# A change to a kernel

A Trainium2 kernel in raw Bass. Each change is traced through the code before it is run; then its result is given, and at the end why.

## The inputs

From the reference program:

~~~python
D_MODEL = 1024
BATCH = 1
SEQ = 512
DEPTH = 2
DEC_BATCH = 8
DEC_SEQ = 1
PAST_LEN = 256
PAGE_SIZE = 128
N_SUB = 3
POOL_WINDOWS = (2, 4, 8, 16)
POOL_GROUPS = 4
POOL_GROUP_DIM = D_MODEL // 16
POOL_WIDTH = POOL_GROUPS * POOL_GROUP_DIM
POOL_STATE = max(POOL_WINDOWS) - 1
HGRN_HEADS = 4
HGRN_K = 128
HGRN_V = D_MODEL // 16
HGRN_F_WIDTH = HGRN_HEADS * HGRN_K
HGRN_I_WIDTH = HGRN_HEADS * HGRN_V
HGRN_CHUNK = 64
F_FLOOR = 1e-30
N_HEADS = 8
N_KV_HEADS = 2
HEAD_DIM = 64
GROUP = N_HEADS // N_KV_HEADS
ATTN_WIDTH = N_HEADS * HEAD_DIM
KV_WIDTH = N_KV_HEADS * HEAD_DIM
IDX_HEADS = 4
IDX_DIM = 64
TOPK_MAX = 256
Q_BLOCK = 128
ROPE_THETA = 10000.0
ATTN_SCALE = HEAD_DIM ** -0.5
IDX_SCALE = (IDX_DIM * IDX_HEADS) ** -0.5
NEG_BIG = -1e30
N_BRANCH = 3
D_FF = 2816
EPS = 1e-6
IN_WIDTH = sum(IN_SPLITS)
kernel_name = 'hybrid_pool_hgrn2_dsa_macaron_step'
~~~

The reference program's inputs, by name, type and shape:

~~~text
x_prompt: float32 [1, 512, 1024]
x_sample: float32 [8, 1, 1024]
c_prompt: float32 [1, 1024]
c_sample: float32 [8, 1024]
cache_k: float32 [2, 20, 128, 2, 64]
cache_v: float32 [2, 20, 128, 2, 64]
cache_ki: float32 [2, 20, 128, 64]
page_table: int32 [8, 2]
state_pool: float32 [2, 8, 15, 256]
state_hgrn: float32 [2, 8, 4, 128, 64]
ada_w: float32 [2, 1024, 9216]
ada_b: float32 [2, 9216]
norm_g: float32 [2, 3, 1024]
ffn_wg: float32 [2, 2, 1024, 2816]
ffn_wu: float32 [2, 2, 1024, 2816]
ffn_wd: float32 [2, 2, 2816, 1024]
w_in: float32 [2, 1024, 5956]
pool_w: float32 [2, 4, 64, 64]
pool_scale: float32 [2, 256]
hgrn_lb: float32 [2, 512]
hgrn_onorm: float32 [2, 64]
q_norm: float32 [2, 64]
k_norm: float32 [2, 64]
w_ba: float32 [2, 256, 1024]
w_bb: float32 [2, 256, 1024]
w_bc: float32 [2, 512, 1024]
w_out: float32 [2, 1024, 1024]
~~~

## The kernel

This version passes the check below. Parts that the changes do not touch are left out, as marked.

~~~python
import numpy as np
import concourse.bass as bass
from concourse import mybir
from contextlib import ExitStack
F32 = mybir.dt.float32
F32R = mybir.dt.float32r
U32 = mybir.dt.uint32
I32 = mybir.dt.int32
ACT = mybir.ActivationFunctionType
ALU = mybir.AluOpType
AX = mybir.AxisListType
P = 128
DEPTH = 2
D_MODEL = 1024
KT = D_MODEL // P
SEQ = 512
NB = 8
COLS = SEQ + NB
HALF = COLS // 2
# ... lines 20 to 26 left out
N_SUB = 3
# ... lines 28 to 30 left out
HH, HK, HV = 4, 128, 64
# ... lines 32 to 48 left out
SPLIT_PIECE = 512
SLOT = 2048
ROT = 15
CC = 1 + NB
# ... lines 53 to 62 left out
for _name, _n, _ in SEGMENTS:
# ... lines 64 to 66 left out
USED = {name: used for name, _, used in SEGMENTS}
SLOTS = {name: n for name, n, _ in SEGMENTS}
ADA_CHUNKS = 4
ADA_N = 384
ADA_SLOTS = 2 * KT
# ... lines 72 to 82 stand in the diff
                          ("pc", 2, 2), ("out", 4, 1)] + ffn_stages(1)
STREAM0, LOADS0, STREAM_SLOTS, PIECES, _at, _loads = {}, {}, {}, {}, 0, 0
# ... lines 85 to 91 left out
for _name, _, _ in STREAM:
# ... lines 93 to 126 left out
    for stage, first, per in (("q0", 0, 2), ("ga1", 4, 4), ("q1", 20, 2), ("gc", 24, 4)):
# ... lines 128 to 134 left out
        stage, slot, place = fill_place(i)
# ... lines 136 to 154 left out
    if stage[0] in "qp":
        return 8 * (s + 1)
    return (s + 1) * (2 if stage[:2] == "do" else 4)
PIECE = 4 * P
SUM_2, ROW_11, SUM_1, SUM_3, ROW_22, ROW_12, SUM_4 = range(7)
KIND, PAIR, PLACE, FREE, EARLY = {}, {}, {}, {}, {}
SUMS_BEFORE, CASTS_BEFORE, LOWS_BEFORE, UPS_BEFORE = {}, {}, {}, {}
def plan_places():
    last, sums, casts, lows, ups = {}, 0, 0, 0, 0
    for l in range(DEPTH):
        for stage, slots, _ in STREAM:
# ... lines 166 to 179 left out
            for slot, kind in enumerate(kinds):
# ... lines 181 to 191 left out
                else:
# ... lines 193 to 197 left out
                    done = [("early", early + 1 + order.index(piece)) if piece in order else None
                            for piece in (SUM_2, ROW_11, SUM_1, SUM_3)]
                    done[2] = ("main", main + 1)
                    done += [("main", main + 2), ("main", main + 3), ("main", main + 4)]
                    last.update(dict(zip(at, done)))
# ... lines 203 to 209 stand in the diff
              (0, "down00", 7, range(28, 32)), (0, "up01", 3, range(32, 36)), (0, "up01", 6, range(36, 40)),
              (0, "down01", 4, range(40, 44)), (0, "up02", 2, range(44, 48)),
# ... lines 212 to 239 left out
    for sub, steps in ADA_GAPS.items():
# ... lines 241 to 251 left out
    pieces, at = [], 0
# ... lines 253 to 275 left out
def x_updates(sub):
    return X_TILES * (sub // N_SUB) + (0, PARTS * KT, (PARTS + 1) * KT)[sub % N_SUB]
# ... lines 278 to 285 stand in the diff
        keys += [(l, "pooled", c) for c in (0, 1, 2)]
        keys += [(l, "ya", c, h) for c in (0, 1) for h in (0, 1)]
        for hd in range(HH):
            keys.append((l, "level", hd, LEVELS[0]))
            if hd > 0:
                keys.append((l, "o", hd - 1))
# ... lines 292 to 356 left out
def build(nc, d):
    ctx = ExitStack()
    with ctx:
# ... lines 360 to 370 left out
        h_hi = sb("h_hi", [P, KT, SEQ + P], F32R)
        h_lo_at = cursor[0]
        h_lo = sb("h_lo", [P, KT, SEQ + P], F32R)
        raw = [sb(f"raw{j}", [P, SLOT]) for j in range(2)]
        w_hi = [sb(f"w_hi{j}", [P, SLOT], F32R) for j in range(2)]
        w_lo = [sb(f"w_lo{j}", [P, SLOT], F32R) for j in range(2)]
        ada_row = sb("ada_row", [P, ADA_COLS])
        mod = [sb(f"mod{j}", [P, 24, CC]) for j in range(N_SUB)]
        ada_select = sb("ada_select", [P, ADA_CHUNKS, CC])
        ada_b = sb("ada_b", [P, DEPTH * N_SUB, 24])
        norm_g = sb("norm_g", [P, DEPTH * N_SUB, KT])
        cond = sb("cond", [P, KT, CC])
        ident = sb("ident", [P, P])
        ones = sb("ones", [P, P])
        lb = sb("lb", [P, DEPTH, HH])
        lb_rest = sb("lb_rest", [P, DEPTH, HH])
        lb_tmp = sb("lb_tmp", [P, 4, HH])
# ... lines 388 to 395 left out
        sqrt_warm = sb("sqrt_warm", [P, 1])
        silu_warm = sb("silu_warm", [P, 1])
        eps = sb("eps", [P, 1])
        h_s = sb("h_s", [P, KT, NB])
        base = cursor[0]
        def area(name, shape, at, dt=F32):
# ... lines 402 to 422 left out
        sq_sum = area("sq_sum", [P, COLS], 56480)
        scaled = area("scaled", [P, KT, SEQ], 16640)
        t_tmp = [area(f"t_tmp{j}", [P, 4, HALF], 4160 * (j + 1)) for j in range(3)]
        sq_last = area("sq_last", [P, COLS], 33280)
        root = area("root", [P, COLS], 35360)
        sq = [area("sq0", [P, COLS], 54400), area("sq1", [P, COLS], 35360)]
# ... lines 429 to 510 left out
        mrg_lo = area("mrg_lo", [P, KT, COLS], 77792, F32R)
# ... lines 512 to 517 stand in the diff
            if branch == 1 or n < 4:
                return gate_e[:, 4 + n % 4]
            return gate_y[:, n - 4]
        bank = [ctx.enter_context(nc.psum_tensor(f"bank{b}", [P, 512], F32)) for b in range(8)]
        ada_bank = bank[7]
# ... lines 523 to 528 left out
        w_loaded = [sem(f"w_loaded{j}") for j in range(2)]
        head_split = [sem(f"head_split{j}") for j in range(2)]
        w_split = [sem(f"w_split{j}") for j in range(2)]
        ada_loaded = [sem(f"ada_loaded{j}") for j in range(ADA_RING + 10 + ADA_HIGH + ADA_SPARE)]
        ada_used = sem("ada_used")
        ada_taken0 = sem("ada_taken0")
        ada_row_ready = sem("ada_row_ready")
        ada_turned = sem("ada_turned")
        ada_taken = sem("ada_taken")
        main_full = sem("main_full")
        early_full = sem("early_full")
        piece_cast = sem("piece_cast")
# ... lines 541 to 554 left out
        lb_exp = sem("lb_exp")
        x_updated = sem("x_updated")
        tile_squared = sem("tile_squared")
        squares_added = sem("squares_added")
        last_squared = sem("last_squared")
        root_ready = sem("root_ready")
        ms_ready = sem("ms_ready")
        scaled_ready = sem("scaled_ready")
        h_hi_ready = sem("h_hi_ready")
        h_lo_ready = sem("h_lo_ready")
# ... lines 565 to 615 left out
        def main_unit(l, stage, n=0):
# ... lines 617 to 624 left out
        def wait_side(eng, *key):
            n, b, _ = side_unit(*key)
            eng.wait_ge(side_full, n + 1)
            return bank[4 + b], side_taken[b]
        def wait_side_taken(eng, *key):
            n, b, use = side_unit(*key)
            eng.wait_ge(side_taken[b], use + 1)
        def main_use(l, stage, r=0):
            return (LAYER_MAIN * l + MAIN0[stage]) // 4 + r
        def slot_use(l, stage, r=0):
            return (LAYER_STREAM * l + STREAM0[stage]) // 2 + r
        def slot_loads(l, stage, r=0):
            return 16 * (LAYER_LOADS * l + LOADS0[stage] + PIECES[stage] * (r + 1))
# ... lines 638 to 641 left out
        def pair_cols(l, stage, slot):
            return slice(2 * PIECE * PAIR[(l, stage, slot)], 2 * PIECE * (PAIR[(l, stage, slot)] + 1))
# ... lines 644 to 646 left out
        def up_bank(hf):
            return bank[2 * hf][:, 0:HALF]
        def gate_bank(hf):
            return bank[2 * hf + 1][:, 0:HALF]
# ... lines 651 to 661 left out
            def link(self, ins):
                ins.then_inc(self.sem, 1)
                self.n += 1
                self.eng.wait_ge(self.sem, self.n + self.extra)
# ... lines 666 to 723 left out
        def _(sp):
            sp.dma_start(cond[:], d["cond"]).then_inc(cond_loaded, 16)
            def load_ada(n):
                kind, i = ada_buffer(n)
                sub, part, k = n // KT // ADA_PARTS, n // KT % ADA_PARTS, n % KT
                if ada_previous(n) is not None:
                    sp.wait_ge(ada_used, ada_previous(n) + 1)
                for half_, first, at, count in ada_pieces(n):
                    if ada_in_rows(n):
                        rows, row = (ada_low, 2 * i) if i < ADA_LOW else (ada_high, 2 * (i - 10))
                        dst = rows[:, row + at // SEQ, at % SEQ:at % SEQ + count]
                    else:
                        tile = ada_tile(kind, i)
                        dst = tile[:].rearrange("p a n -> p (a n)")[:, at:at + count]
                    sp.dma_start(dst, d["ada"][sub * ADA_SLOTS + half_ * KT + k, :, first:first + count])\
# ... lines 739 to 746 stand in the diff
                    before = (l, stage.replace("down", "up"), UP[int(stage[5])] + slot - 2) if stage[0] == "d" else None
                if before is not None and kind_of(*before) == "S":
                    sp.wait_ge(sum_split, 4 * (SUMS_BEFORE[before] + 1))
            def load_w(l, stage, r, j):
# ... lines 751 to 753 left out
                sp.dma_start(raw[j][:, 0:n],
                             d["w"][bass.ds(l * LAYER_SLOTS + SLOT0[stage] + 2 * r + j, 1), :, 0:n]
                             .rearrange("o p n -> p (o n)")).then_inc(w_loaded[j], 16)
            def load_mix(l, slot):
# ... lines 758 to 761 left out
                sp.dma_start(raw[j][:], d["w"][l * LAYER_SLOTS + MIX_SOURCE[MIX[slot]]]).then_inc(w_loaded[j], 16)
            def load_gates(l, stage, slot, tiles):
# ... lines 764 to 767 left out
                for i, (branch, n) in enumerate(tiles):
                    source, at = divmod(3 * n + branch, 2)
                    sp.dma_start(raw[j][:, i * KT * P:(i + 1) * KT * P],
                                 d["w"][l * LAYER_SLOTS + GATE_SOURCE[source], :, at * KT * P:(at + 1) * KT * P])                      .then_inc(w_loaded[j], 16)
            def load_yab(l, stage, slot):
                j, first = slot % 2, 2 * (stage == "q1")
                sp.wait_ge(w_split[j], slot_use(l, stage, slot // 2) + PRIMED)
                sp.dma_start(raw[j][:, 0:KT * P].rearrange("p (t n) -> p t n", t=2),
                             d["w"][l * LAYER_SLOTS + BRANCH_SOURCE[first + slot]]
                             .rearrange("p (t n) -> p t n", t=2)[:, :, 0:KT * P // 2]).then_inc(w_loaded[j], 16)
            def load_yc(l, slot):
                j = slot % 2
                sp.wait_ge(w_split[j], slot_use(l, "pc", slot // 2) + PRIMED)
                for i in range(2):
                    sp.dma_start(raw[j][:, i * KT * P:(i + 1) * KT * P].rearrange("p (t n) -> p t n", t=2),
# ... lines 783 to 789 stand in the diff
            pages = [sp.value_load(page_ids[0:1, n:n + 1], min_val=0, max_val=d["cache_k"].shape[1] - 1)
# ... lines 791 to 852 left out
        def _(pool):
# ... lines 854 to 859 left out
            def split(l, stage, r, j):
                n = COLUMNS[stage]
                pool.wait_ge(head_split[j], slot_use(l, stage, r) + 1)
                for first in range(0, n, SPLIT_PIECE):
                    cols = slice(first, min(n, first + SPLIT_PIECE))
# ... lines 865 to 867 left out
            def low(l, stage, slot, piece, semaphore):
                src = raw[slot % 2][:, {ROW_11: 2, ROW_22: 1, ROW_12: 3}[piece] * PIECE:][:, 0:PIECE]
                pool.tensor_tensor(place(w_lo, l, stage, slot, piece), src,
                                   place(w_hi, l, stage, slot, piece).bitcast(F32), ALU.subtract).then_inc(semaphore, 1)
            def direct_low(l, stage, slot, buf):
# ... lines 873 to 877 left out
                for i in range(2):
                    cols = slice(at + i * PIECE, at + (i + 1) * PIECE)
# ... lines 880 to 883 left out
            def up_split(l, stage, slot):
                casts = CASTS_BEFORE[(l, stage, slot)]
                if kind_of(l, stage, slot) == "S":
                    pool.wait_ge(piece_cast, casts + 2)
                    low(l, stage, slot, ROW_11, piece_split)
                    pool.wait_ge(piece_cast, casts + 5)
                    low(l, stage, slot, ROW_22, piece_split)
                    pool.wait_ge(piece_cast, casts + 6)
                    low(l, stage, slot, ROW_12, w_split[slot % 2])
                    return
                for buf in range(2):
                    direct_low(l, stage, slot, buf)
            def add_square(sub, k):
                pool.wait_ge(tile_squared, (KT - 1) * sub + k + 1)
                if k > 1:
                    pool.wait_ge(squares_added, ADDED * sub + k - 1)
                pool.tensor_tensor(sq_sum[:], sq_sum[:], sq[k % 2][:], ALU.add).then_inc(squares_added, 1)
            def first_mix(l):
                pool.wait_ge(head_split[0], slot_use(l, "mix") + 1)
                for first in range(0, SLOT, SPLIT_PIECE):
                    if first == SLOT // 2:
                        pool.wait_ge(x_updated, x_updates(N_SUB * l + 1))
                    cols = slice(first, first + SPLIT_PIECE)
# ... lines 907 to 909 left out
            def last_stage(l, stage, slots, sub):
# ... lines 911 to 917 left out
                if sub % N_SUB == 1:
                    add_square(sub, KT - 2)
                    first_mix(l)
                    pool.wait_ge(h_lo_ready, 9 * (sub + 1))
# ... lines 922 to 929 left out
                else:
                    add_square(sub, KT - 4)
                    add_square(sub, KT - 3)
                    direct_low(*up, 1, 0)
                    add_square(sub, KT - 2)
# ... lines 935 to 946 stand in the diff
                    if sub == N_SUB * l or sub == N_SUB * DEPTH:
                        first = 2 if stage == "mix" else 0
                        with pool.Fori(first // 2, slots // 2) as r:
# ... lines 950 to 954 left out
        def _(act):
# ... lines 956 to 966 left out
            load_sp(onorm[:], d["hgrn_onorm"].partition_broadcast(P)).then_inc(const_loaded, 16)
# ... lines 968 to 975 stand in the diff
                    act.wait_ge(main_full, filled)
                n = COLUMNS[stage]
                s.copy(w_hi[j][:, 0:n], raw[j][:, 0:n]).then_inc(head_split[j], 1)
# ... lines 979 to 981 left out
            def cast(l, stage, slot, piece):
                if slot == STREAM_SLOTS[stage]:
                    if piece == ROW_11:
                        down_head(l, stage.replace("up", "down"), 0)
                    if piece == SUM_4:
                        down_head(l, stage.replace("up", "down"), 1)
                    return
                key, j = (l, stage, slot), slot % 2
                loaded = slot_loads(l, stage, slot // 2)
                if kind_of(*key) == "D":
                    if piece not in (SUM_1, SUM_4):
                        return
                    buf = int(piece == SUM_4)
                    act.wait_ge(w_loaded[j], loaded)
                    wait_place(FREE[key][2 * buf])
                    wait_place(FREE[key][2 * buf + 1])
                    s.copy(w_hi[buf][:, pair_cols(*key)], raw[j][:, 2 * buf * PIECE:2 * (buf + 1) * PIECE])\
                     .then_inc(head_split[j] if buf else piece_cast, 1)
                    return
                wait_place(FREE[key][piece])
                if piece in (SUM_1, SUM_2, SUM_3, SUM_4):
                    made = {SUM_1: 1, SUM_2: 2, SUM_3: 3, SUM_4: 4}[piece]
                    act.wait_ge(sum_made, 4 * SUMS_BEFORE[key] + made)
                else:
                    act.wait_ge(w_loaded[j], loaded)
                src = {SUM_1: sum1[:], SUM_2: sum2[:]}.get(piece)
                if src is None:
                    at = {SUM_3: 0, ROW_22: 1, ROW_11: 2, SUM_4: 2, ROW_12: 3}[piece]
                    src = raw[j][:, at * PIECE:(at + 1) * PIECE]
                s.copy(place(w_hi, *key, piece), src).then_inc(head_split[j] if piece == SUM_4 else piece_cast, 1)
# ... lines 1012 to 1039 left out
            def last_stage(l, stage, sub, first, per):
                slots = STREAM_SLOTS[stage]
                tiles = KT // slots
# ... lines 1043 to 1066 left out
            def square(sub, k):
                if sub == 0:
                    act.wait_ge(x_loaded, 32)
                else:
                    act.wait_ge(x_updated, x_updates(sub) - KT + k + 1)
                if k > 2:
                    act.wait_ge(squares_added, ADDED * sub + k - 2)
                s.activation(sq[k % 2][:] if k else sq_sum[:], x[:, k, :], ACT.Square).then_inc(tile_squared, 1)
            def last_square(sub):
                if sub == 0:
                    act.wait_ge(x_loaded, 32)
                else:
                    act.wait_ge(x_updated, x_updates(sub))
                s.activation(sq_last[:], x[:, KT - 1, :], ACT.Square).then_inc(last_squared, 1)
# ... lines 1081 to 1085 left out
            def ffn_up(l, stage):
                tiles, f = STREAM_SLOTS[stage], int(stage[2])
                start = stage[3] == "0"
                for slot in range(tiles):
# ... lines 1090 to 1093 left out
                    square = kind_of(*key) == "D"
                    def silu(hf):
# ... lines 1096 to 1100 left out
                        s.activation(silu_g[:, hf, :], gate_bank(hf), ACT.Silu).then_inc(main_taken[2 * hf + 1], 1)
                    def high(hf):
                        act.wait_ge(prod_ready, count + hf + 1)
                        s.copy(mid_hi[:, slot, half(hf)], up_bank(hf)).then_inc(mid_hi_ready, 1)
                    if start and slot == 0:
                        silu(0)
                        silu(1)
                        if N_SUB * l + 2 * f > 0:
                            act.wait_ge(ada_used, ADA_GAPS[N_SUB * l + 2 * f][-1] + 1)
                        else:
                            act.wait_ge(ada_used, ADA_FIRST)
# ... lines 1112 to 1123 stand in the diff
                    elif square:
                        if start and slot == 2:
                            t_head(l, f, 3)
                        cast(l, stage, slot + 1, SUM_2)
                        cast(l, stage, slot + 1, ROW_11)
# ... lines 1129 to 1137 left out
                    else:
                        act.wait_ge(early_full, early(key, ROW_11))
                        s.copy(p1[:], up_bank(0)).then_inc(p1_copied, 1)
# ... lines 1141 to 1144 left out
                        cast(l, stage, slot + 1, SUM_3)
                        silu(0)
                        cast(l, stage, slot + 1, ROW_22)
                        cast(l, stage, slot + 1, ROW_12)
# ... lines 1149 to 1170 stand in the diff
                if sub in (1, 3, 4):
# ... lines 1172 to 1192 stand in the diff
                    act.wait_ge(ada_used, ADA_GAPS[sub][-1] + 1)
                    mixer_loads(l)
                    act.wait_ge(h_lo_ready, 9 * (sub + 1))
# ... lines 1196 to 1208 left out
            def token_unit(l, name, u):
# ... lines 1210 to 1212 left out
                if u == 0:
                    for a in range(4):
                        src = bank[unit % 4][32 * a:32 * a + NB, 0:HD]
                        cols = slice(a * HD, (a + 1) * HD)
# ... lines 1217 to 1552 left out
        def _(dve):
            v = nc.vector
            steps = Chain(dve, vector_step)
            link = steps.link
            def bc(ap, shape):
# ... lines 1558 to 1563 stand in the diff
            v.tensor_tensor(lb_tmp[:, 1], lb[:, 1], lb_tmp[:, 2], ALU.subtract).then_inc(lb_exp, 1)
            dve.wait_ge(lb_exp, 2)
            link(v.tensor_tensor(lb_tmp[:, 2], lb_tmp[:, 0], lb_tmp[:, 1], ALU.add))
            link(v.reciprocal(lb_tmp[:, 3], lb_tmp[:, 2]))
            link(v.tensor_tensor(lb_tmp[:, 0], lb_tmp[:, 0], lb_tmp[:, 3], ALU.mult))
# ... lines 1569 to 1573 left out
            def ada_rows(part):
                dve.wait_ge(ada_used, KT * (part + 1))
                v.tensor_copy(ada_row[:], ada_sums(part)).then_inc(ada_row_ready, 1)
            def ada_take(part):
                sub, which = divmod(part, ADA_PARTS)
                dve.wait_ge(ada_turned, part + 1)
                src = ada_sums(part)[:, 0:KT * CC].rearrange("p (t c) -> p t c", c=CC)
                md = mod[sub % N_SUB]
                for first, tile, count in ADA_RUNS[which]:
                    tiles = slice(tile, tile + count)
                    last = v.tensor_tensor(md[:, tiles, :], src[:, first:first + count, :],
                                           bc(ada_b[:, sub, tiles].unsqueeze(2), [P, count, CC]), ALU.add)
                    if part % 2 == 1 and first == 0:
                        last.then_inc(ada_taken, 1)
                if part % 2 == 1:
                    last.then_inc(side_taken[side_unit(*ada_key(part))[1]], 1)
                    wait_side_taken(dve, *ada_key(part))
                else:
                    last.then_inc(ada_taken, 1)
                dve.wait_ge(ada_taken, part + 1)
# ... lines 1594 to 1601 left out
            def norm(sub):
                l, j3 = divmod(sub, N_SUB)
                md = mod[sub % N_SUB]
                dve.wait_ge(ada_taken, ADA_PARTS * sub + 2)
                link(v.scalar_tensor_tensor(out=md[:, 8:16, :], in0=md[:, 8:16, :], scalar=1.0,
# ... lines 1607 to 1632 stand in the diff
                scale_tile(0)
                v.tensor_tensor(h_s[:], h_s[:], bc(rstd_s[:, 0:NB].unsqueeze(1), [P, KT, NB]), ALU.mult)\
                 .then_inc(done_s, 1)
# ... lines 1636 to 1643 stand in the diff
                                ALU.subtract).then_inc(h_lo_ready, 1)
                for k in range(2, KT):
                    scale_tile(k)
# ... lines 1647 to 1653 stand in the diff
            def statistics(sub):
                l, j3 = divmod(sub, N_SUB)
                roots = 8 * l + (0, 2, 6)[j3]
                parts = []
                for n, cols in ((0, slice(0, SEQ)), (1, slice(SEQ, COLS))):
                    src, _ = wait_side(dve, l, "norm", j3, n)
                    dve.wait_ge(root_ready, roots + n + 1)
                    parts.append((src[:, 0:cols.stop - cols.start], root[:, cols]))
                for op0, scalar in ((ALU.add, D_MODEL * EPS), (ALU.mult, -0.5 / D_MODEL), (ALU.add, 1.5)):
                    for out, y in parts:
                        last = v.scalar_tensor_tensor(out=out, in0=out, scalar=scalar, in1=y, op0=op0, op1=ALU.mult)
                        steps.note(last)
                        steps.after(len(parts) - 1)
                steps.after(0)
            def sums(l, stage, slot, step):
# ... lines 1669 to 1673 left out
                if step == "sum1":
                    dve.wait_ge(w_loaded[j], slot_loads(l, stage, slot // 2))
                    v.tensor_tensor(sum1[:], g0, g1, ALU.add).then_inc(sum_made, 1)
# ... lines 1677 to 1694 left out
            def t_values(l, f, i):
                sub = N_SUB * l + 2 * f
                md, n = mod[sub % N_SUB], 4 * (2 * l + f)
# ... lines 1698 to 1762 left out
                    def low(hf):
                        dve.wait_ge(prod_ready, count + hf + 1)
                        dve.wait_ge(mid_hi_ready, count + hf + 1)
                        v.tensor_tensor(mid_lo[:, slot, half(hf)], up_bank(hf), mid_hi[:, slot, half(hf)].bitcast(F32),
                                        ALU.subtract).then_inc(main_taken[2 * hf], 1)
# ... lines 1768 to 2227 left out
            def merge(l):
                def tail(i):
                    n, hf = divmod(i, 2)
                    dve.wait_ge(mrg_hi_ready, 16 * l + i + 1)
                    v.tensor_tensor(mrg_lo[:, n, half(hf)], part[:, i % 2, :], mrg_hi[:, n, half(hf)].bitcast(F32),
                                    ALU.subtract).then_inc(mrg_lo_ready, 1)
# ... lines 2234 to 2236 left out
                for i in range(2 * KT):
# ... lines 2238 to 2245 left out
                    v.tensor_tensor(part[:, i % 2, :], out, gate_tile(0, n)[:, half(hf)], ALU.add)\
                     .then_inc(main_taken[unit % 4], 1)
                    wait_unit_taken(dve, unit)
                    if i > 0:
# ... lines 2250 to 2267 stand in the diff
                    if f == 0:
                        norm(sub + 1)
# ... lines 2270 to 2282 left out
        def _(pe):
# ... lines 2284 to 2303 left out
            def moving(hi, lo, hf):
                return (lambda k: hi[:, k, half(hf)]), (lambda k: lo[:, k, half(hf)])
            def wait_slot(l, stage, r, j):
                pe.wait_ge(w_split[j], slot_use(l, stage, r) + 1 + PRIMED)
            def take_main(b, use):
                pe.wait_ge(main_taken[b], use + PRIMED)
            def ada(n):
# ... lines 2311 to 2317 stand in the diff
                if opens:
                    open_side(*ada_key(part))
                out = ada_sums(part)
                for a in range(ADA_CHUNKS):
                    last = mm(out[32 * a:32 * a + CC, :], cond[:, k, :], ada_weights(n, a),
# ... lines 2323 to 2325 left out
                last.then_inc(ada_used, 1)
            def ada_turn(part):
                pe.wait_ge(ada_row_ready, part + 1)
# ... lines 2329 to 2332 left out
            def statistics(sub):
                l, j3 = divmod(sub, N_SUB)
                outs = [open_side(l, "norm", j3, n) for n in (0, 1)]
                parts = [(outs[0][:, 0:SEQ], slice(0, SEQ)), (outs[1][:, 0:NB], slice(SEQ, COLS))]
                pe.wait_ge(squares_added, ADDED * (sub + 1))
                for out, cols in parts:
                    mm(out, ones[:], sq_sum[:, cols], start=True, stop=False)
                fill = list(ADA_GAPS.get(sub, ()))
                early = [n for n in fill[:2] if n % (2 * KT) != KT]
                early = early if fill[:1] == early[:1] else []
                for n in early:
                    ada(n)
                pe.wait_ge(last_squared, sub + 1)
                for out, cols in parts:
                    mm(out, ones[:], sq_last[:, cols], start=False, stop=True).then_inc(side_full, 1)
# ... lines 2348 to 2354 stand in the diff
                    mm(out, wl, xh, start=False, stop=False)
                    last = mm(out, wh, xl, start=False, stop=(k == KT - 1))
                    if k == KT - 1:
                        last.then_inc(main_full, 1)
            def ada_after(l, stage, slot):
                if (l, stage, slot) in ADA_TURN:
                    ada_turn(ADA_TURN[(l, stage, slot)])
# ... lines 2362 to 2383 stand in the diff
                    if kind_of(l, stage, slot) == "D":
# ... lines 2385 to 2388 left out
            def wait_gate(l, stage, slot):
                pe.wait_ge(piece_split, LOWS_BEFORE[(l, stage, slot)] + 1)
            def wait_up(l, stage, slot):
                wait_slot(l, stage, slot // 2, slot % 2)
            def direct_weights(l, stage, slot):
                at = pair_cols(l, stage, slot).start
                def blk(tile):
                    return lambda k: tile[:, at + k * P:at + (k + 1) * P]
                return [(blk(w_hi[buf]), blk(w_lo[buf])) for buf in range(2)]
            def direct_slot(l, stage, slot):
# ... lines 2399 to 2402 left out
                for hf in range(2):
                    take_main(2 * hf + 1, use)
                    product(gate_bank(hf), ks, gate, moving(h_hi, h_lo, hf)).then_inc(main_full, 1)
# ... lines 2406 to 2409 left out
            def sums_slot(l, stage, slot):
# ... lines 2411 to 2413 left out
                def piece_product(out, piece, x_hi, x_lo, start, stop):
                    wh, wl = place(w_hi, *key, piece), place(w_lo, *key, piece)
                    for k in range(4):
                        cols = slice(k * P, (k + 1) * P)
# ... lines 2418 to 2904 left out
            def merge(l):
# ... lines 2906 to 2929 left out
                def out_slot(r, j):
                    wait_slot(l, "out", r, j)
                    for b in range(4):
                        take_main(b, main_use(l, "out", 2 * r + j))
# ... lines 2934 to 2936 left out
                    out_slot(1, j)
# ... lines 2938 to 2950 stand in the diff
                    if sub > 0:
                        statistics(sub)
# ... lines 2953 to 2974 left out
def kernel(**inputs):
# ... lines 2976 to 2981 left out
    def per_slot(w, tiles):
        p, n, k, _ = w.shape
        return w.reshape(p, n // tiles, tiles * k * P).transpose(1, 0, 2)
    w = np.zeros((DEPTH * LAYER_SLOTS, P, SLOT), np.float32)
    for l in range(DEPTH):
        at = LAYER_SLOTS * l
        w_in = a["w_in"][l]
        cuts = np.cumsum((256, 512, 512, 256, 256, 512, 128, 128, 256, 64, 4))
        u, hq, hf, hi, hg, aq, ak, av, iq, ik, iw, gl = np.split(w_in, cuts, axis=1)
# ... lines 2991 to 3013 left out
        for stage, slots in order.items():
# ... lines 3015 to 3085 left out
~~~

## The check

Each version is built for the chip and then run in the instruction-level simulator with its race detector on. The run must end, and the outputs must be finite and agree with the reference within bounds. A version can fail by a data race, a semaphore race, a deadlock, NaN or inf, wrong values, a read of memory that it has not written, or a refusal by the build. The simulator fills memory that was never written with NaN and refuses most reads of bytes that still belong to an earlier tile. The race detector takes semaphore waits and drains, with what follows from them, as order. Queue order serves between TensorE's matmuls and transposes, except in the row-tile case below; on another engine it does not order a compute instruction's write after an earlier compute instruction's read, whatever the distance. It also counts as data races, when nothing orders them, two engines on one PSUM bank and 32-partition quadrant, reads included; two matmuls from different row tiles of one tiling mode into one bank and quadrant; and two Pool instructions in which different Q7 cores both read or both write the same 16 partitions, the cores being counted from each operand's start partition. A wait on an engine's compute instruction covers its earlier compute instructions. Most reads of SBUF or PSUM bytes last written under another tensor's name are refused, padding included.

## Change 1, to the kernel above

~~~diff
--- before.py
+++ after.py
@@ -72,11 +72,14 @@
 ADA_PARTS = 3
 ADA_COLS = 256
 ADA_Q = ADA_COLS // P
-ADA_PIECES = (((0, 0, 640), (1, 0, 384)), ((0, 640, 512), (1, 384, 512)), ((0, 1152, 384), (1, 896, 640)))
-ADA_RUNS = (((0, 0, 3), (3, 6, 2), (5, 3, 3)), ((0, 8, 1), (1, 12, 3), (4, 9, 3), (7, 15, 1)),
+ADA_PIECES = (((0, 0, 384), (0, 640, 128), (1, 0, 128), (1, 384, 384)),
+              ((1, 128, 256), (0, 384, 256), (0, 768, 384), (1, 768, 128)),
+              ((0, 1152, 384), (1, 896, 640)))
+ADA_RUNS = (((0, 0, 3), (3, 8, 1), (4, 3, 1), (5, 9, 3)), ((0, 4, 2), (2, 6, 2), (4, 12, 3), (7, 15, 1)),
             ((0, 18, 3), (3, 16, 2), (5, 21, 3)))
 ADA_FIRST = 2 * KT
-ADA_STAT = 10
+ADA_STAT = 5
+ADA_MEET = {11: 0, 12: 1, 13: 2, 15: 3}
 def ffn_stages(f):
     return [stage for p_, n in enumerate(UP) for stage in ((f"up{f}{p_}", n, 1), (f"down{f}{p_}", KT, 1))]
 STREAM = ffn_stages(0) + [("mix", 12, 1), ("ga0", 4, 2), ("q0", 2, 1), ("ga1", 4, 2), ("q1", 2, 1), ("gc", 4, 2),
@@ -203,7 +206,7 @@
                     sums, casts, lows = sums + 1, casts + 6, lows + 2
 plan_places()
 ADA_GAPS = {1: range(48, 64), 2: range(64, 74), 3: range(88, 104), 4: range(120, 136), 5: range(136, 144)}
-BUSY = {0: 17, 2: 8, 5: 3}
+BUSY = {0: 17}
 ADA_LOW, ADA_HIGH, ADA_SPARE = 4, 3, 4
 ADA_RING = 5
 ADA_VISITS = ((0, "up00", 2, range(16, 20)), (0, "up00", 4, range(20, 24)), (0, "down00", 3, range(24, 28)),
@@ -278,8 +281,8 @@
 def side_order():
     keys = []
     for l in range(DEPTH):
+        keys += [(l, "norm", 0, n) for n in (0, 1)]
         keys += [(l, "ada", 1)] if l == 0 else []
-        keys += [(l, "norm", 0, n) for n in (0, 1)]
         keys += [(l, "ada", part_) for part_ in ((3, 5) if l == 0 else (11, 13))]
         keys += [(l, "norm", 1, n) for n in (0, 1)]
         keys += [(l, "ada", (7, 15)[l])]
@@ -512,6 +515,8 @@
         gate_e = sb("gate_e", [P, 8, COLS], at=x_at)
         gate_y = area("gate_y", [P, 4, COLS], 0)
         part = area("part", [P, 2, HALF], 94880)
+        def tiles_ready(sub, k):
+            return 9 * sub + k + (2 if sub > 0 or k >= KT // 2 else 1)
         def gate_tile(branch, n):
             if branch == 0:
                 return gate_e[:, n] if n < 4 else gate_f[:, n - 4]
@@ -739,8 +744,6 @@
                       .then_inc(ada_loaded[ada_semaphore(n)], 16)
             for k in range(2):
                 sp.dma_start(x[:, 4 * k:4 * k + 4, :], d["x"][:, 4 * k:4 * k + 4, :]).then_inc(x_loaded, 16)
-            for n in range(10):
-                load_ada(n)
             def wait_sums(l, stage, slot):
                 before = (l, stage, slot - 2)
                 if slot < 2 and stage[0] in "du":
@@ -783,7 +786,7 @@
                                  d["w"][l * LAYER_SLOTS + BRANCH_SOURCE[2 * slot + i]]
                                  .rearrange("p (t n) -> p t n", t=2)[:, :, KT * P // 2:]).then_inc(w_loaded[j], 16)
             load_w(0, "up00", 0, 0)
-            for n in range(10, ADA_FIRST):
+            for n in range(ADA_FIRST):
                 load_ada(n)
             load_w(0, "up00", 0, 1)
             sp.wait_ge(const_loaded, 16 * 12)
@@ -935,12 +938,13 @@
                     direct_low(*up, 0, 1)
                 pool.wait_ge(h_lo_ready, 9 * (sub + 1))
                 direct_low(*up, 1, 1)
-            for k in range(1, KT - 1):
-                add_square(0, k)
+            up_split(0, "up00", 0)
+            pool.wait_ge(h_lo_ready, tiles_ready(0, KT - 2))
+            up_split(0, "up00", 1)
             for l in range(DEPTH):
                 for stage, slots, _ in STREAM:
                     if stage[:2] == "up":
-                        for slot in range(2 if stage[3] == "0" and (l, stage) != (0, "up00") else 0, slots):
+                        for slot in range(2 if stage[3] == "0" else 0, slots):
                             up_split(l, stage, slot)
                         continue
                     sub = N_SUB * l + {f"down0{LAST}": 1, "out": 2, f"down1{LAST}": 3}.get(stage, 0)
@@ -968,8 +972,6 @@
             act.wait_ge(setup_done, 4)
             act.wait_ge(cond_loaded, 16)
             s.activation(cond[:], cond[:], ACT.Silu).then_inc(cond_ready, 1)
-            act.wait_ge(lb_exp, 1)
-            s.activation(lb_tmp[:, 0:2, :], lb_tmp[:, 0:2, :], ACT.Exp).then_inc(lb_exp, 1)
             def head(l, stage, r, j, filled):
                 act.wait_ge(w_loaded[j], slot_loads(l, stage, r))
                 if filled is not None:
@@ -1112,12 +1114,12 @@
                         t_head(l, f, 0)
                         high(0)
                         high(1)
+                        cast(l, stage, 2, SUM_1)
                         t_head(l, f, 1)
                     elif start and slot == 1:
                         silu(0)
                         silu(1)
                         t_head(l, f, 2)
-                        cast(l, stage, 2, SUM_1)
                         high(0)
                         cast(l, stage, 2, SUM_4)
                         high(1)
@@ -1149,22 +1151,47 @@
                         high(0)
                         cast(l, stage, slot + 1, SUM_4)
                         high(1)
+            def roots(sub):
+                l, j3 = divmod(sub, N_SUB)
+                for n, cols in ((0, slice(0, SEQ)), (1, slice(SEQ, COLS))):
+                    src, _ = wait_side(act, l, "norm", j3, n)
+                    s.activation(root[:, cols], src[:, 0:cols.stop - cols.start], ACT.Abs_reciprocal_sqrt,
+                                 scale=1.0 / D_MODEL, bias=eps[:]).then_inc(root_ready, 1)
+            def first_norm():
+                for k in range(KT - 1):
+                    square(0, k)
+                last_square(0)
+                cast(0, "up00", 0, SUM_1)
+                cast(0, "up00", 0, SUM_4)
+                act.wait_ge(lb_exp, 1)
+                s.activation(lb_tmp[:, 0:2, :], lb_tmp[:, 0:2, :], ACT.Exp).then_inc(lb_exp, 1)
+                s.activation(sqrt_warm[:], ones[:, 0:1], ACT.Abs_reciprocal_sqrt)
+                roots(0)
+                for k in range(KT):
+                    if k % (KT // 2) == 0:
+                        tiles = slice(k, k + KT // 2)
+                        act.wait_ge(scaled_ready, k + 1)
+                        last = s.copy(h_hi[:, tiles, SEQ:COLS], h_s[:, tiles, :])
+                        if k > 0:
+                            last.then_inc(h_hi_ready, 1)
+                    act.wait_ge(scaled_ready, tiles_ready(0, k))
+                    s.copy(h_hi[:, k, 0:SEQ], scaled[:, k, :]).then_inc(h_hi_ready, 1)
+                    if k >= KT // 2:
+                        i = k - KT // 2
+                        act.wait_ge(w_loaded[1], slot_loads(0, "up00"))
+                        at = pair_cols(0, "up00", 1).start + i % 2 * PIECE
+                        last = s.copy(w_hi[i // 2][:, at:at + PIECE], raw[1][:, i * PIECE:(i + 1) * PIECE])
+                        if i % 2 == 1:
+                            last.then_inc(head_split[1] if i == 3 else piece_cast, 1)
+                s.activation(silu_warm[:], ones[:, 0:1], ACT.Silu)
             def norm(sub):
                 l, j3 = divmod(sub, N_SUB)
                 md = mod[sub % N_SUB]
                 if sub == 0:
-                    for k in range(KT - 1):
-                        square(0, k)
-                    s.activation(sqrt_warm[:], ones[:, 0:1], ACT.Abs_reciprocal_sqrt)
-                    last_square(0)
-                for n, cols in ((0, slice(0, SEQ)), (1, slice(SEQ, COLS))):
-                    src, _ = wait_side(act, l, "norm", j3, n)
-                    s.activation(root[:, cols], src[:, 0:cols.stop - cols.start], ACT.Abs_reciprocal_sqrt,
-                                 scale=1.0 / D_MODEL, bias=eps[:]).then_inc(root_ready, 1)
-                if sub == 0:
-                    cast(0, "up00", 0, SUM_1)
-                    cast(0, "up00", 0, SUM_4)
-                elif j3 == 1:
+                    first_norm()
+                    return
+                roots(sub)
+                if j3 == 1:
                     head_after(l, f"down0{LAST}", KT - 1)
                 else:
                     cast(l, f"up{j3 // 2}0", 1, SUM_4)
@@ -1172,21 +1199,11 @@
                     act.wait_ge(ada_used, ADA_GAPS[sub][0] + ADA_LOW + ADA_HIGH)
                 for k in range(KT):
                     act.wait_ge(scaled_ready, 9 * sub + (k + 2 if k > 1 else k + 1))
-                    if sub == 0:
-                        s.copy(h_hi[:, k, 0:SEQ], scaled[:, k, :]).then_inc(h_hi_ready, 1)
-                    else:
-                        s.activation(h_hi[:, k, 0:SEQ], scaled[:, k, :], ACT.Identity,
-                                     bias=md[:, k, 0:1]).then_inc(h_hi_ready, 1)
+                    s.activation(h_hi[:, k, 0:SEQ], scaled[:, k, :], ACT.Identity,
+                                 bias=md[:, k, 0:1]).then_inc(h_hi_ready, 1)
                     if k == 0:
                         act.wait_ge(scaled_ready, 9 * sub + 3)
                         s.copy(h_hi[:, :, SEQ:COLS], h_s[:]).then_inc(h_hi_ready, 1)
-                    if sub == 0 and 1 <= k <= 4:
-                        act.wait_ge(w_loaded[1], slot_loads(0, "up00"))
-                        cols = slice((k - 1) * PIECE, k * PIECE)
-                        at = pair_cols(0, "up00", 1).start + (k - 1) % 2 * PIECE
-                        last = s.copy(w_hi[(k - 1) // 2][:, at:at + PIECE], raw[1][:, cols])
-                        if k % 2 == 0:
-                            last.then_inc(head_split[1] if k == 4 else piece_cast, 1)
                 if j3 != 1:
                     s.activation(silu_warm[:], ones[:, 0:1], ACT.Silu)
                 if j3 == 1:
@@ -1558,6 +1575,12 @@
                 return ap.to_broadcast(shape)
             v.memset(ada_bank[:], 0.0).then_inc(ada_taken0, 1)
             v.memset(ada_sums(1), 0.0).then_inc(ada_taken0, 1)
+            v.memset(bank[5][:], 0.0).then_inc(ada_taken0, 1)
+            for k in range(1, KT - 1):
+                dve.wait_ge(tile_squared, k + 1)
+                if k > 1:
+                    dve.wait_ge(squares_added, k - 1)
+                v.tensor_tensor(sq_sum[:], sq_sum[:], sq[k % 2][:], ALU.add).then_inc(squares_added, 1)
             dve.wait_ge(const_loaded, 16 * 12)
             link(v.tensor_tensor(lb_tmp[:, 2], lb[:, 0], lb[:, 1], ALU.max))
             link(v.tensor_tensor(lb_tmp[:, 0], lb[:, 0], lb_tmp[:, 2], ALU.subtract))
@@ -1607,26 +1630,15 @@
                                             in1=bc(norm_g[:, sub, :].unsqueeze(2), [P, KT, CC]),
                                             op0=ALU.add, op1=ALU.mult))
                 link(v.tensor_tensor(h_s[:], x[:, :, SEQ:COLS], md[:, 8:16, 1:CC], ALU.mult))
-                if sub > 0:
-                    statistics(sub)
+                statistics(sub)
                 rstd, done = wait_side(dve, l, "norm", j3, 0)
                 rstd_s, done_s = wait_side(dve, l, "norm", j3, 1)
                 def scale_tile(k):
-                    if sub == 0:
-                        if k >= UNIT_TILES:
-                            unit_tile(k)
-                        v.tensor_scalar(scaled[:, k, :], scaled[:, k, :], md[:, 8 + k, 0:1], md[:, k, 0:1],
-                                        ALU.mult, ALU.add).then_inc(scaled_ready, 1)
-                        return
                     v.scalar_tensor_tensor(out=scaled[:, k, :], in0=x[:, k, 0:SEQ], scalar=md[:, 8 + k, 0:1],
                                            in1=rstd[:, 0:SEQ], op0=ALU.mult, op1=ALU.mult).then_inc(scaled_ready, 1)
                 def low_tile(k):
                     dve.wait_ge(h_hi_ready, 9 * sub + (k + 2 if k else 1))
                     dve.wait_ge(scaled_ready, 9 * sub + (k + 2 if k > 1 else k + 1))
-                    if sub == 0:
-                        v.tensor_tensor(h_lo[:, k, 0:SEQ], scaled[:, k, :], h_hi[:, k, 0:SEQ].bitcast(F32),
-                                        ALU.subtract).then_inc(h_lo_ready, 1)
-                        return
                     v.scalar_tensor_tensor(out=h_lo[:, k, 0:SEQ], in0=scaled[:, k, :], scalar=md[:, k, 0:1],
                                            in1=h_hi[:, k, 0:SEQ].bitcast(F32),
                                            op0=ALU.add, op1=ALU.subtract).then_inc(h_lo_ready, 1)
@@ -1636,8 +1648,7 @@
                 wait_side_taken(dve, l, "norm", j3, 1)
                 scale_tile(1)
                 v.tensor_tensor(h_s[:], h_s[:], md[:, 0:8, 1:CC], ALU.add).then_inc(scaled_ready, 1)
-                if sub > 0:
-                    dve.wait_ge(ada_used, ADA_GAPS[sub][0] + ADA_LOW)
+                dve.wait_ge(ada_used, ADA_GAPS[sub][0] + ADA_LOW)
                 low_tile(0)
                 dve.wait_ge(h_hi_ready, 9 * sub + 2)
                 v.tensor_tensor(h_lo[:, :, SEQ:COLS], h_s[:], h_hi[:, :, SEQ:COLS].bitcast(F32),
@@ -1647,7 +1658,6 @@
                     low_tile(k - 1)
                 v.tensor_copy(sqrt_warm[:], rstd[:, 0:1]).then_inc(done, 1)
                 low_tile(KT - 1)
-            UNIT_TILES = 6
             def unit_tile(k):
                 rstd, _ = wait_side(dve, 0, "norm", 0, 0)
                 link(v.tensor_tensor(scaled[:, k, :], x[:, k, 0:SEQ], rstd[:, 0:SEQ], ALU.mult))
@@ -2250,18 +2260,65 @@
                         tail(i - 1)
                 tail(2 * KT - 1)
                 dve.wait_ge(x_restored, 32 * (l + 1))
+            def first_half(part):
+                md, tiles, gains = mod[0], slice(4 * part, 4 * part + 4), slice(8 + 4 * part, 12 + 4 * part)
+                rstd, _ = wait_side(dve, 0, "norm", 0, 0)
+                rstd_s, done_s = wait_side(dve, 0, "norm", 0, 1)
+                def scale(k):
+                    v.tensor_scalar(scaled[:, k, :], scaled[:, k, :], md[:, 8 + k, 0:1], md[:, k, 0:1],
+                                    ALU.mult, ALU.add).then_inc(scaled_ready, 1)
+                def low(k):
+                    if k == 4 * part:
+                        dve.wait_ge(h_hi_ready, k + 1)
+                        dve.wait_ge(scaled_ready, k + 1)
+                        last = v.tensor_tensor(h_lo[:, tiles, SEQ:COLS], h_s[:, tiles, :],
+                                               h_hi[:, tiles, SEQ:COLS].bitcast(F32), ALU.subtract)
+                        if part == 1:
+                            last.then_inc(h_lo_ready, 1)
+                    dve.wait_ge(h_hi_ready, tiles_ready(0, k))
+                    dve.wait_ge(scaled_ready, tiles_ready(0, k))
+                    v.tensor_tensor(h_lo[:, k, 0:SEQ], scaled[:, k, :], h_hi[:, k, 0:SEQ].bitcast(F32),
+                                    ALU.subtract).then_inc(h_lo_ready, 1)
+                link(v.scalar_tensor_tensor(out=md[:, gains, :], in0=md[:, gains, :], scalar=1.0,
+                                            in1=bc(norm_g[:, 0, tiles].unsqueeze(2), [P, 4, CC]),
+                                            op0=ALU.add, op1=ALU.mult))
+                link(v.tensor_tensor(h_s[:, tiles, :], x[:, tiles, SEQ:COLS], md[:, gains, 1:CC], ALU.mult))
+                scaled_s = v.tensor_tensor(h_s[:, tiles, :], h_s[:, tiles, :],
+                                           bc(rstd_s[:, 0:NB].unsqueeze(1), [P, 4, NB]), ALU.mult)
+                if part == 0:
+                    link(scaled_s)
+                else:
+                    scaled_s.then_inc(done_s, 1)
+                    wait_side_taken(dve, 0, "norm", 0, 1)
+                last = v.tensor_tensor(h_s[:, tiles, :], h_s[:, tiles, :], md[:, tiles, 1:CC], ALU.add)
+                if part == 1:
+                    last.then_inc(scaled_ready, 1)
+                scale(4 * part)
+                for k in range(4 * part + 1, 4 * part + 4):
+                    scale(k)
+                    low(k - 1)
+                low(4 * part + 3)
+            statistics(0)
             ada_rows(0)
+            unit_tile(0)
+            unit_tile(1)
             ada_take(0)
-            statistics(0)
-            for k in range(UNIT_TILES - 1):
+            unit_tile(2)
+            unit_tile(3)
+            first_half(0)
+            for k in range(4, KT - 1):
                 unit_tile(k)
             ada_rows(1)
-            unit_tile(UNIT_TILES - 1)
+            unit_tile(KT - 1)
+            rstd, done = wait_side(dve, 0, "norm", 0, 0)
+            v.tensor_copy(sqrt_warm[:], rstd[:, 0:1]).then_inc(done, 1)
             ada_take(1)
+            first_half(1)
             for l in range(DEPTH):
                 for f in range(2):
                     sub = N_SUB * l + 2 * f
-                    norm(sub)
+                    if sub > 0:
+                        norm(sub)
                     for p_ in range(PARTS):
                         ffn_up(l, f"up{f}{p_}")
                         residual(l, f"down{f}{p_}", sub, 1, KT)
@@ -2311,7 +2368,7 @@
                 part, k = divmod(n, KT)
                 pe.wait_ge(ada_loaded[ada_semaphore(n)], ada_arrival(n))
                 if n == 0:
-                    pe.wait_ge(ada_taken0, 2)
+                    pe.wait_ge(ada_taken0, 3)
                 if k == 0 and part % 2 == 0 and part > 0:
                     pe.wait_ge(ada_taken, part - 1)
                 opens = k == 0 and part % 2 == 1
@@ -2348,7 +2405,7 @@
                 for n in fill[len(early):]:
                     ada(n)
             def wait_h(sub, k):
-                pe.wait_ge(h_lo_ready, 9 * sub + k + 2)
+                pe.wait_ge(h_lo_ready, tiles_ready(sub, k))
             def split_products(outs, ks, w, xs):
                 for out, k, (wh, wl), (xh, xl) in zip(outs, ks, w, xs):
                     mm(out, wh, xh, start=(k == 0), stop=False)
@@ -2362,22 +2419,29 @@
                 if (l, stage, slot) in ADA_STEP:
                     for n in ADA_STEP[(l, stage, slot)]:
                         ada(n)
+            def open_first(l, stage):
+                wait_gate(l, stage, 0)
+                wait_up(l, stage, 0)
+                for b in range(4):
+                    take_main(b, main_use(l, stage))
+            def first_tile(l, stage, sub, k):
+                (gh, gl), (uh, ul) = direct_weights(l, stage, 0)
+                (x0h, x0l), (x1h, x1l) = moving(h_hi, h_lo, 0), moving(h_hi, h_lo, 1)
+                wait_h(sub, k)
+                split_products([gate_bank(0), gate_bank(1), up_bank(0), up_bank(1)], [k] * 4,
+                               [(gh(k), gl(k))] * 2 + [(uh(k), ul(k))] * 2,
+                               [(x0h(k), x0l(k)), (x1h(k), x1l(k))] * 2)
             def ffn_up(l, stage, sub=None):
                 tiles, first = STREAM_SLOTS[stage], 0
                 if sub is not None:
-                    wait_gate(l, stage, 0)
-                    wait_up(l, stage, 0)
-                    for b in range(4):
-                        take_main(b, main_use(l, stage))
+                    if sub > 0:
+                        open_first(l, stage)
+                    if sub == 0:
+                        pe.wait_ge(ada_taken, 1)
                     for _ in range(BUSY.get(sub, 0)):
-                        mm(bank[3][:, 0:P], ident[:], ident[:], start=True, stop=True)
-                    (gh, gl), (uh, ul) = direct_weights(l, stage, 0)
-                    (x0h, x0l), (x1h, x1l) = moving(h_hi, h_lo, 0), moving(h_hi, h_lo, 1)
-                    for k in range(KT):
-                        wait_h(sub, k)
-                        split_products([gate_bank(0), gate_bank(1), up_bank(0), up_bank(1)], [k] * 4,
-                                       [(gh(k), gl(k))] * 2 + [(uh(k), ul(k))] * 2,
-                                       [(x0h(k), x0l(k)), (x1h(k), x1l(k))] * 2)
+                        mm(ada_bank[:, 0:P], ident[:], ident[:], start=True, stop=True)
+                    for k in range(KT // 2 if sub == 0 else 0, KT):
+                        first_tile(l, stage, sub, k)
                     ada_after(l, stage, 0)
                     first = 1
                 for slot in range(first, tiles):
@@ -2938,13 +3002,16 @@
             pe.wait_ge(cond_ready, 1)
             for n in range(ADA_FIRST):
                 ada(n)
-                if n == KT - 1:
+                if n == ADA_STAT - 1:
                     pe.wait_ge(const_loaded, 16 * 12)
                     pe.wait_ge(setup_done, 4)
+                    statistics(0)
+                if n in ADA_MEET:
+                    if ADA_MEET[n] == 0:
+                        open_first(0, "up00")
+                    first_tile(0, "up00", 0, ADA_MEET[n])
                 if n % KT == KT - 1:
                     ada_turn(n // KT)
-                if n == ADA_STAT - 1:
-                    statistics(0)
             for l in range(DEPTH):
                 for f in range(2):
                     sub = N_SUB * l + 2 * f
~~~

### Trace

1. The diff in order.
- `ADA_PIECES`/`ADA_RUNS` regroup adaLN columns for parts 0 and 1. `ADA_STAT` goes 10 to 5 and `ADA_MEET` is added.
- `BUSY` keeps only sub 0.
- `side_order` puts norm 0 ahead of ada 1.
- `tiles_ready` is new.
- SP loads w slot 0 before all 16 ada tiles.
- Pool drops the first squares, and its second `up_split` waits on `h_lo_ready`.
- ACT moves the lb Exp, moves `cast(l, stage, 2, SUM_1)` earlier, and gains `roots` and `first_norm`.
- DVE adds a memset of `bank[5]` and the squares, `norm` loses its sub 0 branches, and `first_half` and a new prologue appear.
- PE waits `ada_taken0` 3, gains `open_first`/`first_tile`, sends BUSY to `ada_bank`, and interleaves tiles 0..3.

2. Column maps. The old runs show half 0 in 128-column steps as tiles 0,1,2,6,7,8,12,13,14,18,19,20, and half 1 as 3,4,5,9,10,11,15,16,17,21,22,23.
- New part 0 is (0,0,384) = 0,1,2; (0,640,128) = 8; (1,0,128) = 3; (1,384,384) = 9,10,11. The runs (0,0,3),(3,8,1),(4,3,1),(5,9,3) match.
- New part 1 is 4,5; 6,7; 12,13,14; 15, and its runs match too.
- The widths sum to 1024 twice, and parts 0 to 2 cover all 24 tiles once.
- No new piece of parts 0 and 1 crosses column 512 of its destination, so row placement needs no split there. The old 640-wide piece did cross it, so a fixed two-transfer count would not have fitted before. `ada_arrival` itself is left out.

3. Side banks. Norm 0 takes units 0 and 1, and ada 1 takes unit 2. `bank[4 + b]`, with bank 7 as `ada_bank`, gives banks 4, 5 and 6. Would ada 5, unit 4 on bank 5, read unwritten rows, since norm writes only `outs[1][:, 0:NB]`? Ada matmuls fill rows 32a to 32a+8 only, while `ada_rows` copies all. `v.memset(bank[5][:], 0.0)` writes them, and PE waits `ada_taken0` for 3. Unit 3 on bank 4 follows a full 512-column norm result.

4. Squares. ACT writes `sq_sum` at k=0 and sq[1] at k=1. DVE at k=1 waits `tile_squared` 2 and raises `squares_added` to 1. ACT at k=3 waits 1 before rewriting sq[1]. DVE at k=6 waits `tile_squared` 7 and `squares_added` 5, and ends at 6. PE wants `ADDED`. `range(1, KT - 1)` gave six increments in the removed Pool loop too, so the total is unchanged. `root` shares bytes 35360 with sq1, but ACT writes it only after `side_full`, which PE raises after `squares_added`. That orders it.

5. Prologue deadlock check.
- ACT runs squares, the casts of slot 0, then waits `lb_exp` 1. DVE reaches it after the squares and constants, and its wait for 2 is met by ACT's Exp.
- PE issues ada 0..4, then statistics, needing only squares and `last_squared`.
- ACT `roots(0)` feeds DVE `statistics(0)`. DVE then waits `ada_used` 8 and raises `ada_row_ready`. PE turns part 0 after n=7.
- At n=11 PE enters `open_first`, needing Pool's low parts of slot 0. These rest on ACT casts made before `roots`.
- `first_tile` k=0 needs `h_lo_ready` 1, from `first_half(0)`, which needs only part 0.
- At n=15 ada runs before tile 3, so `ada_used` 16 follows, then `ada_turn(1)` meets DVE's `ada_rows(1)`. No cycle is present.

6. Counts in `first_half`.
- Part 0: the h_s add has no increment and `scale` 0..3 gives `scaled_ready` 1..4. ACT copies the tail of tiles 0..3 without increment, then h_hi tile 0 gives `h_hi_ready` 1. DVE waits 1, which covers the earlier tail copy. `h_lo_ready` for tiles 0..3 is 1..4, matching `tiles_ready(0,k)` = k+1.
- Part 1: h_s gives `scaled_ready` 5 and scale(4) gives 6. ACT waits 5, copies the tail for `h_hi_ready` 5, waits 6, and copies tile 4 for 6. DVE waits 5, writes the low tail for `h_lo_ready` 5, then waits 6 and gives 6.
- Tile 7 ends at 9, equal to `9 * (sub + 1)`. PE waits 6..9 for tiles 4..7, and for k=0 the tail in half 1 is covered by count 1.

7. Same-engine reads. The Trainium skill's VectorE page says DRAIN does not make a read after write safe. In `first_half` the gain, the first h_s multiply and part 0's second multiply are linked. Part 1's second raises `done_s` and then `wait_side_taken` runs. `low` waits `scaled_ready` before reading scaled and h_s. After `ada_take(1)` the `side_taken` wait covers its last run. `unit_tile` links its product. These hazards are closed.

8. Do ada weights not yet consumed lie under h_hi or h_lo when `first_norm` and `first_half(0)` write them? Row buffers exist (`ada_low`, `ada_high`), and the old sub 0 wrote h only after `ada_used` 16. Later norms guard h_lo by the gap's first `ADA_LOW` = 4 and, for sub 1, 3 and 4, h_hi by 4+3 = 7. The new prologue has passed `ada_used` 8 first, which covers seven if the first sixteen are placed alike. `ada_buffer` is left out, so this stays a residual risk. Scaled tiles 5 and 6 now also precede `ada_used` 16. Later norms write scaled with no such wait, which suggests no overlap.

9. BUSY. It writes `ada_bank[:, 0:P]` after `ada_taken` 1, when DVE has read the part 0 turn. `ada` part 2 restarts later. Leftover identity values in unused rows are finite, as turned values there already were, and `ada_select` picks rows. The PSUM page says `first_mm` clears bits in its own bank only, so the open groups in banks 0..3 survive the interleaved ada matmuls.

10. The earlier cast of slot 2. Only SUM_1 and SUM_4 are cast for it, so it is kind D and waits `w_loaded[0]` and its places, not `sum_made`. Slot 0's products are complete by `high(1)`, and the cast order is kept.

11. Pool waits `h_lo_ready` 8 before slot 1. ACT's h_hi for k≥4 waits only `w_loaded[1]`, supplied by SP without Pool's slot 1. PE's first tile uses slot 0 alone. The wait completes.

12. Weighing: the printed counts, maps and banks agree, and nothing fails on every schedule. The riskiest new access is h_hi/h_lo written while ada 12..15 are pending. `dve.wait_ge(ada_used, KT * (part + 1))`, at 8, covers the row buffers as later gaps use them. The forecast is a pass, with a data race there as the main alternative.

Verdict before the run: it passes the check (chance of passing: 77 in 100).

### Result

The version passed the check. It also gave the right result on a Trainium2 chip.

## Why change 1 passed

A near version read memory that it had not written, or went out of bounds:

~~~text
RuntimeError: Attempt to read data for psum tensor bank5 (id: 6) accessed memory that's partially uninitialized
~~~

From that version to this one:

~~~diff
--- before.py
+++ after.py
@@ -1576,4 +1576,5 @@
             v.memset(ada_bank[:], 0.0).then_inc(ada_taken0, 1)
             v.memset(ada_sums(1), 0.0).then_inc(ada_taken0, 1)
+            v.memset(bank[5][:], 0.0).then_inc(ada_taken0, 1)
             for k in range(1, KT - 1):
                 dve.wait_ge(tile_squared, k + 1)
@@ -2368,5 +2369,5 @@
                 pe.wait_ge(ada_loaded[ada_semaphore(n)], ada_arrival(n))
                 if n == 0:
-                    pe.wait_ge(ada_taken0, 2)
+                    pe.wait_ge(ada_taken0, 3)
                 if k == 0 and part % 2 == 0 and part > 0:
                     pe.wait_ge(ada_taken, part - 1)
~~~

The easiest place to break was PSUM coverage after `side_order` put `(l, "norm", 0, n)` ahead of `(l, "ada", 1)`. The second norm result now holds unit 1, which is bank 5, and writes only `outs[1][:, 0:NB]`, 8 columns. An ada unit that later takes bank 5 writes rows `32 * a:32 * a + CC`, 9 in each group of 32, while `ada_rows` copies whole sums with `v.tensor_copy(ada_row[:], ada_sums(part))`. Before the reorder the full 512-column norm result was in bank 5 ahead of that read, and `v.memset(ada_sums(1), 0.0)` covered bank 4.

`v.memset(bank[5][:], 0.0).then_inc(ada_taken0, 1)` now writes the remaining rows. `pe.wait_ge(ada_taken0, 3)` places all three memsets before the first matmul, so the memset neither races with PE nor erases a result.

The near version lacks only this memset and waits for 2. Its run stopped with a read of `bank5` that is "partially uninitialized". The message does not name the reader; it is likely the `ada_rows` copy of the first ada part placed there. The rule, that every byte such a copy reads must have been written, comes from the check's text and the message.

The trace in hindsight. The forecast was right, and step 3 decided it: it asked about bank 5 and closed it with the memset and the wait for 3. The bank cycle is not printed, but the printed order supports its three side banks. PE fills ada 1, unit 2, from n=8, while DVE still reads both norm results and releases them only after `ada_rows(1)`, so the three units need separate banks. If the units rotate in order, ada 5, unit 4, is then the reader in bank 5.

Step 5 is too narrow in "needing only squares and `last_squared`". Before `statistics(0)` PE also waits `const_loaded` for 16 * 12 and `setup_done` for 4. The run shows that these waits complete.

Step 11 is false in "ACT's h_hi for k≥4 waits only `w_loaded[1]`". Tile 4 is copied before that wait, only tiles 5 to 7 follow it, and every copy also waits `scaled_ready`. Its conclusion stands.

Step 2's remark on a fixed transfer count, step 8's buffer placement and step 10's kind for slot 2 rested on left-out lines. The pass settles step 8's doubt for the simulator, and the correct chip result agrees.

To carry over. When a change reorders the users of rotating PSUM banks, recount which bank each partly written result now occupies, and check that every full-width read there still has an ordered write beneath all its rows and columns.
